# A change to a kernel

A Trainium2 kernel in Tile for eight cores. Each change is traced through the code before it is run; then its result is given, and at the end why.

## The inputs

From the reference program:

~~~python
D_MODEL = 1024
BATCH = 1
SEQ = 512
DEPTH = 1
DEC_BATCH = 1
DEC_SEQ = 256
PAST_LEN = 128
DIL_PAIRS = ((128, 1), (512, 4), (2048, 16))
N_DIL_GROUPS = 3
A_HEADS_PER_GROUP = 4
A_HEADS = N_DIL_GROUPS * A_HEADS_PER_GROUP
A_HEAD_DIM = 64
A_QKV = A_HEADS * A_HEAD_DIM
A_OUT = A_HEADS_PER_GROUP * A_HEAD_DIM
Q_BLOCK = 128
NEG_INF = -1e30
N_REL_BUCKETS = 32
REL_MAX_DISTANCE = 1024
GLA_HEADS = 4
GLA_K_WIDTH = D_MODEL // 2
GLA_V_WIDTH = D_MODEL
GLA_DK = GLA_K_WIDTH // GLA_HEADS
GLA_DV = GLA_V_WIDTH // GLA_HEADS
GATE_RANK = 16
GATE_TAU = 16.0
GLA_CHUNK = 64
N_GROUPS = 4
EXPERTS_PER_GROUP = 8
N_EXPERTS = N_GROUPS * EXPERTS_PER_GROUP
EXPERT_FF = 256
TOP_K_INNER = 2
EPS = 1e-6
SPLITS = (A_QKV, A_QKV, A_QKV, GLA_K_WIDTH, GLA_K_WIDTH, GLA_V_WIDTH, GLA_V_WIDTH, GATE_RANK, GATE_RANK, D_MODEL, D_MODEL)
IN_WIDTH = sum(SPLITS)
kernel_name = 'hybrid_dilated_gla_hmoe_encoder'
_drawn_inputs = setup_float32
def setup_float32(seed: int = 0) -> dict:
    key = jax.random.key(0)
    ks = jax.random.split(key, 24)
    nrm = lambda k, shape, s: jax.random.normal(k, shape, jnp.float32) * s
    L = DEPTH
    return {
        'x_prompt': nrm(ks[0], (BATCH, SEQ, D_MODEL), 1.0),
        'x_sample': nrm(ks[1], (DEC_BATCH, DEC_SEQ, D_MODEL), 1.0),
        'norm_mix': 1.0 + nrm(ks[2], (L, D_MODEL), 0.02),
        'w_in': nrm(ks[3], (L, D_MODEL, IN_WIDTH), D_MODEL ** -0.5),
        'rel_bias': nrm(ks[4], (N_REL_BUCKETS, A_HEADS), 0.5),
        'w_gate_f': nrm(ks[5], (L, GATE_RANK, GLA_K_WIDTH), GATE_RANK ** -0.5),
        'b_gate_f': nrm(ks[6], (L, GLA_K_WIDTH), 0.1),
        'w_gate_b': nrm(ks[7], (L, GATE_RANK, GLA_K_WIDTH), GATE_RANK ** -0.5),
        'b_gate_b': nrm(ks[8], (L, GLA_K_WIDTH), 0.1),
        'gla_norm': 1.0 + nrm(ks[9], (L, GLA_DV), 0.02),
        'w_proj_a': nrm(ks[10], (L, A_OUT, D_MODEL), A_OUT ** -0.5),
        'w_proj_b': nrm(ks[11], (L, GLA_V_WIDTH, D_MODEL), GLA_V_WIDTH ** -0.5),
        'w_out': nrm(ks[12], (L, D_MODEL, D_MODEL), D_MODEL ** -0.5),
        'norm_moe': 1.0 + nrm(ks[13], (L, D_MODEL), 0.02),
        'w_router_group': nrm(ks[14], (L, D_MODEL, N_GROUPS), D_MODEL ** -0.5),
        'b_router_group': nrm(ks[15], (L, N_GROUPS), 0.01),
        'w_router_expert': nrm(ks[16], (L, D_MODEL, N_EXPERTS), D_MODEL ** -0.5),
        'b_router_expert': nrm(ks[17], (L, N_EXPERTS), 0.01),
        'w_exp_gate': nrm(ks[18], (L, N_EXPERTS, D_MODEL, EXPERT_FF), D_MODEL ** -0.5),
        'w_exp_up': nrm(ks[19], (L, N_EXPERTS, D_MODEL, EXPERT_FF), D_MODEL ** -0.5),
        'w_exp_down': nrm(ks[20], (L, N_EXPERTS, EXPERT_FF, D_MODEL), EXPERT_FF ** -0.5),
        'norm_final': 1.0 + nrm(ks[21], (D_MODEL,), 0.02),
    }
def setup_float32(seed=0):
    import zlib
    import numpy as np
    out = dict(_drawn_inputs(seed))
    spreads = {}
    factors = {'gla_norm': 3.179,
     'b_router_group': 53.866,
     'b_router_expert': 10.261,
     'norm_final': 7.541}
    for name, (base, spread) in spreads.items():
        noise = np.random.default_rng([zlib.crc32(name.encode()), seed]).standard_normal(out[name].shape)
        drawn = base * np.exp(spread * noise) if base else spread * noise
        out[name] = __import__('jax').numpy.asarray(drawn.astype(out[name].dtype))
    for name, factor in factors.items():
        out[name] = (out[name] * factor).astype(out[name].dtype)
    return out
def setup_inputs():
    return {k: jnp.asarray(v).astype(jnp.bfloat16) for k, v in setup_float32(0).items()}
~~~

## The kernel

This version passes the check below. Parts that the changes do not touch are left out, as marked.

~~~python
import math
import ml_dtypes
import numpy as np
import concourse.bass as bass
from concourse import mybir
from concourse.libnrt import PhysicalAddress, get_dma_mask_from_physical, logical_to_physical_core_id
from concourse.kernels.custom_comms.mesh import tile_mesh_einops_device as mesh
BF = mybir.dt.bfloat16
F32 = mybir.dt.float32
U16 = mybir.dt.uint16
ACT = mybir.ActivationFunctionType
ALU = mybir.AluOpType
AX = mybir.AxisListType
G8 = [list(range(8))]
EPS = 1e-6
CAP = 12
NSL = 5 * CAP
NEG = -1e30
def input_shard_spec():
    return {}
def t5_buckets(rel):
    nb, me = 16, 8
    ret = (rel > 0).astype(np.int64) * nb
    n = np.abs(rel)
    large = me + (np.log(np.maximum(n, 1) / me) / math.log(1024 / me) * (nb - me)).astype(np.int64)
    large = np.minimum(large, nb - 1)
    return (ret + np.where(n < me, n, large)).astype(np.int32)
def t_local():
    l = np.arange(128)
    return 32 * (l // 32) + 4 * (l % 8) + (l % 32) // 8
def constants():
# ... lines 32 to 37 left out
    one = np.ones((128, 1))
    cf = np.concatenate([(tj <= ti) * 1.0 - (tj <= 63), one, (tj <= 63) * 1.0], 1) / 16
    cb = np.concatenate([(tj >= ti) * 1.0 - (tj >= 64), one, (tj >= 64) * 1.0], 1) / 16
    of = (tj > ti) / 16.0
# ... lines 42 to 61 left out
    iota = np.tile((np.arange(NSL) + 1)[None, :], (96, 1)).astype(bf)
# ... lines 63 to 65 left out
def kernel(tc, ins, outs):
    nc = tc.nc
    cst = {k: nc.inline_tensor(v, name="cst_" + k) for k, v in constants().items()}
    scr = nc.dram_tensor("bias_table", [1, 9 * 256], BF)
    pid = nc.sync.partition_id()
# ... lines 71 to 75 left out
    W = ins["w_in"][0].rearrange("(k p) n -> p k n", p=128)
    sy = nc.sync
    V, S, T, P = nc.vector, nc.scalar, nc.tensor, nc.gpsimd
    with tc.sbuf_pool(name="sb", bufs=1) as sb, tc.sbuf_pool(name="wk", bufs=3) as wk:
        act = {}
        def tables_after(name, *insts):
            ld = S.preload_act_table_set(name)
            for inst in insts:
                tc.add_manual_dep(ld.ins, inst.ins.name, mybir.DependencyInfo(mybir.DependencyClass.NoSync, mybir.DependencyReason.DATA), reason="table order")
            return ld
        def nosync(inst, prev):
            tc.add_manual_dep(inst.ins, prev.ins.name, mybir.DependencyInfo(mybir.DependencyClass.NoSync, mybir.DependencyReason.DATA), reason="order on the engine")
        def bank(pool):
            return lambda shape=(128, 512), dt=F32: pool.tile(list(shape), dt, tag="ps", name="ps")
        pc = [tc.psum_pool(name="ps" + nm, bufs=n) for nm, n in (("f", 2), ("a", 4), ("g", 2))]
        pF, pA, pG = [bank(c.__enter__()) for c in pc]
        def maker(pool):
            return lambda name, shape, dt=BF, tag=None: pool.tile(list(shape), dt, name=name, tag=tag or name)
# ... lines 94 to 125 left out
        def load_x(a):
            src = ins["x_prompt"][0][128 * a:128 * a + 128, :] if a < 4 else ins["x_sample"][0][128 * a - 512:128 * a - 384, :]
            sy.dma_start(out=x[:, a, :], in_=src)
# ... lines 129 to 134 left out
        S.dma_start(out=rela[:], in_=ins["rel_bias"][:, :])
# ... lines 136 to 140 left out
        V.tensor_copy(out=relb[0:32, :].unsqueeze(2), in_=rela[:].rearrange("b (g h) -> b g h", g=3)[:, :, bass.ds(vj, 1)])
        V.memset(gT[:], 0.0)
        V.memset(gT[32:33, :], 1.0)
        def piece(out, col):
            sy.dma_start(out=out, in_=W[:, :, col])
# ... lines 146 to 181 left out
        def chunk(ap, n):
            return ap[:, 128 * n:128 * n + 128]
        p = pG()
        mm = None
        def early(n, prev):
            for _ in range(n):
                m = T.matmul(p[:, 0:128], lhsT=ones[:], rhs=ones[:], start=True, stop=True)
                if prev is not None:
                    nosync(m, prev)
                prev = m
            return prev
        early(44, None)
        exps = []
        for i in range(6):
            junk = wk.tile([128, 1024], BF, name="junk")
# ... lines 197 to 201 left out
        def normalize(i):
            h = wk.tile([128, 1024], BF, name="h")
            V.scalar_tensor_tensor(out=h[:], in0=x[:, i, :], scalar=rst[:, i:i + 1], in1=gmix[:], op0=ALU.mult, op1=ALU.mult)
            pt = pA((128, 8, 128), BF)
            for k in range(8):
                mm = T.transpose(out=pt[:, k, :], in_=h[:, 128 * k:128 * k + 128], identity=perm)
            if i == 0:
                early(20, mm)
            V.tensor_copy(out=hT[:, :, 128 * i:128 * i + 128], in_=pt[:])
        def natural(i):
            pk = pA() if i % 3 == 2 else pF()
            for k in range(8):
                T.matmul(pk[:, 0:224], lhsT=chunk(hT[:, k, :], i), rhs=wkv[:, k, :], start=k == 0, stop=k == 7)
            nosync(S.copy(out=kx[:, 0, i, :], in_=pk[:, 0:96]), exps[4 if i < 2 else 5])
            S.copy(out=vN[:, i, :], in_=pk[:, 96:224])
        tcol = tp("tcol", [128, 18])
        tabs = tp("tabs", [18, 128])
        def bias_tables(_):
            p = pG()
            for b in range(18):
                g = max(0, b // 2 - 6)
                T.matmul(p[:, b:b + 1], lhsT=chot[:, 128 * b:128 * b + 128], rhs=relb[:, g:g + 1], start=True, stop=True)
            V.tensor_copy(out=tcol[:], in_=p[:, 0:18])
            pt = pG((128, 8, 128), BF)
            T.transpose(out=pt[0:18, 0, :], in_=tcol[:], identity=idn)
            V.tensor_copy(out=tabs[:], in_=pt[0:18, 0, :])
            sy.dma_start(out=scr[:, :].rearrange("o (b c) -> (o b) c", b=18), in_=tabs[:])
# ... lines 229 to 231 left out
        TOK = [(0, 512), (512, 256)]
# ... lines 233 to 244 left out
        with tc.collective(replica_groups=G8, shared_outs=[kx[:, 1], qGf[64:128, :], kT[0][32:64, :]], sems=1, stream="x") as cc:
            for arm in tc.SwitchCoreId([mybir.EngineType.Pool], n=128):
# ... lines 247 to 250 left out
                for dap, sap in ((kx[:, 1], kx[:, 0]), (qGf[64:128, :], qGf[0:64, :]), (kT[0][32:64, :], kT[0][0:32, :])):
                    cc.remote_dma(dap, sap, remote_sem=cc.sems[0], pid=dst.pnc, routing_id=dst.rid, dma_engine_mask=get_dma_mask_from_physical(me, to))
                cc.wait_inc(cc.sems[0], 3 * get_dma_mask_from_physical(to, me).bit_count(), acquire=[kx[:, 1], qGf[64:128, :], kT[0][32:64, :]])
        P.tensor_copy(out=v0[:, :, bass.ds(pu * 32, 32)], in_=kx[:, 0, :, 64:96])
        got = P.tensor_copy(out=v0[:, :, bass.ds(32 - pu * 32, 32)], in_=kx[:, 1, :, 64:96])
        def later(out, in_):
            ld = sy.dma_start(out=out, in_=in_)
            tc.add_manual_dep(ld.ins, got.ins.name, mybir.DependencyInfo(mybir.DependencyClass.Sync, mybir.DependencyReason.DATA), reason="after the exchange")
# ... lines 259 to 261 left out
        def hank(out, row, n, dyn):
            base = scr[:, :]
            if dyn:
                win = base[:, bass.ds((row - uu) * 256, 256 * n)]
            else:
                win = base[:, row * 256:row * 256 + 256 * n]
            sy.dma_start(out=out, in_=bass.AP(tensor=win.tensor, offset=win.offset, ap=[[1, 128], [256, n], [1, 128]]))
# ... lines 269 to 279 left out
        V.tensor_copy(out=kG[:], in_=pt[:, 0:6, :])
        lgs = ta_("lgs", [128, 6, 256])
        for c in range(3):
# ... lines 283 to 285 left out
            ab = wk.tile([128, 512], F32, tag="h", name="ab")
# ... lines 287 to 303 left out
        S.copy(out=kT[1][0:64, :], in_=p[0:64, 0:384])
# ... lines 305 to 373 left out
        nmoe = t("nmoe", [96, 1024])
        nfin = t("nfin", [96, 1024])
        tri = t("tri", [97, 96])
        iota = t("iota", [96, NSL])
        m32 = t("m32", [97, 2, 32])
        for k in range(4):
# ... lines 380 to 383 left out
        later(out=nmoe[:], in_=ins["norm_moe"][0:1, :].to_broadcast([96, 1024]))
        later(out=nfin[:], in_=ins["norm_final"].rearrange("(o d) -> o d", o=1).to_broadcast([96, 1024]))
        later(out=tri[:], in_=cst["tri"][:, :])
        later(out=iota[:], in_=cst["iota"][:, :])
# ... lines 388 to 391 left out
        def gate_steps():
            for q, wsel in enumerate((wg[:], wm[:, :, 0, :], wm[:, :, 1, :])):
                for o, n in TOK:
                    p = pF()
                    for k in range(8):
                        T.matmul(p[:, 0:n], lhsT=wsel[:, k, :], rhs=hT[:, k, o:o + n], start=k == 0, stop=k == 7)
                    dst = sE[:, :, 96 * q:96 * q + 64] if o == 0 else sE[:, :, 96 * q + 64:96 * q + 96]
                    sg = wk.tile([128, 512], BF, name="sg")
                    if q == 0:
                        S.activation(out=sg[:, 0:n], in_=p[:, 0:n], func=ACT.Tanh, scale=0.5)
                        og = wk.tile([128, 512], F32, tag="junk", name="og")
                        V.scalar_tensor_tensor(out=og[:, 0:n], in0=sg[:, 0:n], scalar=1.0, in1=p[:, 0:n], op0=ALU.add, op1=ALU.mult)
                        P.tensor_scalar(out=dst, in0=og[:, 0:n].rearrange("p (s f) -> p s f", s=8), scalar1=glan[:, 0:1], scalar2=0.5, op0=ALU.mult, op1=ALU.mult)
                    else:
                        act["tanh"] = S.activation(out=sg[:, 0:n].rearrange("p (b i r) -> p b r i", r=4, i=8), in_=p[:, 0:n].rearrange("p (b r i) -> p b r i", r=4, i=8), func=ACT.Tanh, scale=0.5)
                        P.tensor_copy(out=dst, in_=sg[:, 0:n].rearrange("p (s f) -> p s f", s=8))
                    yield
        def attention_steps(q):
            qs = slice(128 * q, 128 * q + 128)
            if q < 2:
                pairs = [(0, b, kT[0][:, 128 * b:128 * b + 128]) for b in range(4)]
            else:
                pairs = [(0, 4, kT[0][:, 512:640]), (0, 5, kT[0][:, 640:768])]
            pairs += [(g, q, kT[g][:, qs]) for g in (1, 2)]
            npair = len(pairs)
            groups = [(0, 4), (4, npair)] if npair > 4 else [(0, 4)]
            m2 = wk.tile([128, 2], F32, name="m2")
            sc = []
            for gi, (lo, hi) in enumerate(groups):
                p = pA()
                sc.append(p)
# ... lines 423 to 425 left out
                elif lo == 0:
                    bsrc = br[q][:].rearrange("p a (b i) -> p b a i", i=8)
                else:
                    bsrc = bd[:].rearrange("p g c -> p (g c)")
                T.matmul(p[:, 0:w], lhsT=anti, rhs=bsrc, start=True, stop=False, skip_group_check=True)
# ... lines 431 to 433 left out
            nm = wk.tile([128, 1], F32, name="nm")
            if len(groups) > 1:
                V.tensor_scalar(out=nm[:], in0=m2[:, 0:1], scalar1=m2[:, 1:2], scalar2=-1.0, op0=ALU.max, op1=ALU.mult)
            else:
                V.tensor_scalar(out=nm[:], in0=m2[:, 0:1], scalar1=-1.0, scalar2=None, op0=ALU.mult)
            yield
            pr = wk.tile([128, 768], BF, tag="h", name="pr")
            ls = wk.tile([128, 2], F32, name="ls")
            for gi, ((lo, hi), p) in enumerate(zip(groups, sc)):
                act["exp"] = S.activation(out=pr[:, 128 * lo:128 * hi], in_=p[:, 0:128 * (hi - lo)], func=ACT.Exp, bias=nm[:], accum_out=ls[:, gi:gi + 1])
            yield
            if len(groups) > 1:
                V.tensor_tensor(out=ls[:, 0:1], in0=ls[:, 0:1], in1=ls[:, 1:2], op=ALU.add)
            V.reciprocal(out=ls[:, 0:1], in_=ls[:, 0:1])
            V.tensor_scalar(out=pr[:, 0:128 * npair], in0=pr[:, 0:128 * npair], scalar1=ls[:, 0:1], scalar2=None, op0=ALU.mult)
            pt = pA((128, 8, 128), BF)
            for e in range(npair):
                T.transpose(out=pt[:, e, :], in_=pr[:, 128 * e:128 * e + 128], identity=idn)
            pT = wk.tile([128, 768], BF, name="pT")
# ... lines 453 to 455 left out
            for e in range(npair):
                g, kt, _ = pairs[e]
                vv = v0[:, kt, :] if g == 0 else v12[:, g - 1, kt, :]
                T.matmul(po[0:64, 0:128], lhsT=vv, rhs=pT[:, 128 * e:128 * e + 128], start=e == 0, stop=e == npair - 1)
            if q < 2:
                dst = sL[0:64, :, 96:128].rearrange("p s (b w) -> p s b w", b=2)[:, :, :, 8 * q:8 * q + 8]
                S.copy(out=dst, in_=po[0:64, 0:128].rearrange("p (s b i) -> p s b i", s=8, b=2))
            else:
                dst = sL[0:64, :, 128:144].rearrange("p s (h i) -> p h s i", h=2)
                S.copy(out=dst, in_=po[0:64, 0:128].rearrange("p (h s i) -> p h s i", h=2, s=8))
            yield
        qI = ta_("qI", [128, 2, 6, 128])
# ... lines 468 to 470 left out
        def prep_steps():
            pd = pA()
            for n in range(6):
                for d in range(2):
                    T.matmul(pd[:, 12 * d + 2 * n:12 * d + 2 * n + 2], lhsT=lgs[:, n, 128 * d:128 * d + 128], rhs=tric[d][:, 128:130], start=True, stop=True)
            S.activation(out=dec[:].rearrange("p d n c -> p (d n c)"), in_=pd[:, 0:24], func=ACT.Exp)
            for n in range(6):
                p = pG()
# ... lines 479 to 482 left out
                eqo = wk.tile([128, 4, 128], BF, name="eqo")
                eq, eo = eqo[:, 0:2], eqo[:, 2:4]
                ek = wk.tile([128, 2, 128], BF, name="ek")
                S.activation(out=eqo[:].rearrange("p a c -> p (a c)"), in_=p[:], func=ACT.Exp)
                S.activation(out=ek[:].rearrange("p a c -> p (a c)"), in_=p[:, 0:256], func=ACT.Exp, scale=-1.0)
                V.tensor_tensor(out=qI[:, :, n, :], in0=eq, in1=qG[:, n, :].unsqueeze(1).to_broadcast([128, 2, 128]), op=ALU.mult)
                V.tensor_tensor(out=kI[:, :, n, :], in0=ek[:], in1=kG[:, n, :].unsqueeze(1).to_broadcast([128, 2, 128]), op=ALU.mult)
# ... lines 490 to 495 left out
        def state_steps():
            for idxs in ((1,), (2, 3)):
                p = pG()
                blocks = [(idx, d, seq) for idx in idxs for d, seq in chains if idx < len(seq)]
                for e, (idx, d, seq) in enumerate(blocks):
                    T.matmul(p[:, 128 * e:128 * e + 128], lhsT=kO[:, d, seq[idx - 1], :], rhs=vN[:, seq[idx - 1], :], start=True, stop=True)
                for e, (idx, d, seq) in enumerate(blocks):
                    prev, cur = seq[idx - 1], seq[idx]
                    pe_ = p[:, 128 * e:128 * e + 128]
                    if idx == 1:
                        V.tensor_scalar(out=sS[:, d, cur, :], in0=pe_, scalar1=dec[:, d, cur, 1:2], scalar2=None, op0=ALU.mult)
                        if len(seq) > 2:
                            V.tensor_copy(out=st[:, d, cur, :], in_=pe_)
                    else:
                        V.scalar_tensor_tensor(out=st[:, d, cur, :], in0=st[:, d, prev, :], scalar=dec[:, d, prev, 0:1], in1=pe_, op0=ALU.mult, op1=ALU.add)
                for idx, d, seq in blocks:
                    if idx > 1:
# ... lines 513 to 515 left out
        def score_steps():
            for m in range(3):
                p = pG()
                for e in range(2):
                    for d in range(2):
                        n = 2 * m + e
                        T.matmul(p[:, 256 * e + 128 * d:256 * e + 128 * d + 128], lhsT=kI[:, d, n, :], rhs=qI[:, d, n, :], start=True, stop=True)
                pv = p[:].rearrange("p (e d c) -> p e d c", e=2, d=2)
                S.copy(out=ab16[m][:], in_=pv[:, :, 1, :])
                V.copy_predicated(out=ab16[m][:], mask=cmask[:].unsqueeze(1).to_broadcast([128, 2, 128]), data=pv[:, :, 0, :])
                yield
        def out_steps():
            for m in range(3):
                po = pG()
                for e2 in range(2):
                    n = 2 * m + e2
                    mm = [(vN[:, n, :], ab16[m][:, e2, :])]
                    for d in range(2):
                        if (d, n) in has:
                            mm.append((sS[:, d, n, :], qI[:, d, n, :]))
                    for e, (a, b) in enumerate(mm):
                        act["pe"] = T.matmul(po[:, 128 * e2:128 * e2 + 128], lhsT=a, rhs=b, start=e == 0, stop=e == len(mm) - 1)
                if m < 2:
                    dst = sL[:, 4 * m:4 * m + 4, 0:64]
                    S.copy(out=dst, in_=po[:, 0:256].rearrange("p (s f) -> p s f", s=4))
                else:
                    act["last"] = S.copy(out=sL[:, :, 64:96], in_=po[:, 0:256].rearrange("p (s f) -> p s f", s=8))
                yield
        def chain(*gens):
            for g in gens:
                yield from g
        def load_experts(which, dep):
            for g in which:
                e = bass.ds(pid + 8 * g, 1)
                for out, src in ((wgu[g][:, :, 0:256], "w_exp_gate"), (wgu[g][:, :, 256:512], "w_exp_up"), (wd[g][:], "w_exp_down")):
                    ld = sy.dma_start(out=out, in_=ins[src][0][e].rearrange("e (k p) f -> p (e k) f", p=128))
                    if dep is not None:
                        tc.add_manual_dep(ld.ins, dep.ins.name, mybir.DependencyInfo(mybir.DependencyClass.Sync, mybir.DependencyReason.DATA), reason="after the exchange")
        def merge(*gens):
            gens = list(gens)
            while gens:
                for g in list(gens):
                    if next(g, gens) is gens:
                        gens.remove(g)
                yield
        def run(*lanes):
            for _ in merge(*lanes):
                pass
        def every(n, g):
            for _ in g:
                for _ in range(n):
                    yield
        def attention():
            g = [attention_steps(q) for q in range(3)]
            for q in (0, 1, 0, 0, 1, 2, 0, 1, 2, 1, 2, 2):
                next(g[q])
                yield
        def gates_and_router():
            g = gate_steps()
            next(g)
            yield
            yield from router_steps()
            yield from g
        run(attention(), chain(prep_steps(), merge(state_steps(), score_steps()), out_steps()), every(1, gates_and_router()))
        mesh(tc, rE[:], sE[:], rearrange="R p S f -> S p R f", replica_groups=G8)
        mesh(tc, rL[:], sL[:], rearrange="R p S f -> S p R f", replica_groups=G8)
        last_x = router_x()
        pjc.__exit__(None, None, None)
        exc = tc.sbuf_pool(name="ex", bufs=1, side="right", reuse_waits="tile")
        tx = maker(exc.__enter__())
        wgu = [tx("wgu%d" % g, [128, 8, 512]) for g in range(4)]
        wd = [tx("wd%d" % g, [128, 2, 1024]) for g in range(4)]
        for c in reversed(pc):
            c.__exit__(None, None, None)
        ppc = tc.psum_pool(name="pp", bufs=7, reuse_waits="tile")
        ps = bank(ppc.__enter__())
        pwc = tc.psum_pool(name="pw", bufs=1, reuse_waits="tile")
        pw = bank(pwc.__enter__())()
        def warm(n, prev):
            for _ in range(n):
                m = T.matmul(pw[:, 0:512], lhsT=idn, rhs=wo[:, 0, 0:512], start=True, stop=True)
                nosync(m, prev)
                prev = m
        warm(6, last_x)
        atc.__exit__(None, None, None)
        moc = tc.sbuf_pool(name="mo", bufs=1, reuse_waits="tile")
        tm = maker(moc.__enter__())
        tables_after("natural_log_exp_and_others", act["exp"], act["tanh"], act["last"])
        oa = tm("oa", [64, 4, 96])
        for u in range(2):
            src = rL[0:64, :, 96:144].rearrange("p (j u) f -> p u j f", u=2)[:, u]
            d = oa[:].rearrange("p j (b hi w) -> p hi j b w", b=3, hi=2)
            for hi in range(2):
                P.tensor_copy(out=d[:, hi, :, :, 8 * u:8 * u + 8], in_=src.rearrange("p j (b hi i) -> p hi j b i", b=3, hi=2)[:, hi])
        o2 = tm("o2", [128, 8, 96], tag="om")
        first = V.tensor_tensor(out=o2[:], in0=rL[:, :, 0:96], in1=rL[:, :, 0:96], op=ALU.mult)
        load_experts(range(3), first)
        p = ps()
        o2v = o2[:].rearrange("p (j u) f -> p u j f", u=2)
        for u in range(2):
            T.matmul(p[:, 0:384].rearrange("p (j f) -> p j f", j=4), lhsT=ones[:], rhs=o2v[:, u], start=u == 0, stop=u == 1)
        rs = tm("rs", [128, 4, 96], F32)
        S.activation(out=rs[:].rearrange("p a b -> p (a b)"), in_=p[:, 0:384], func=ACT.Ln, scale=1.0 / 256, bias=eps[:])
        S.activation(out=rs[:], in_=rs[:], func=ACT.Exp, scale=-0.5)
        ob = tm("ob", [128, 8, 96])
        obf = tm("obf", [128, 8, 96], F32, tag="ft")
        V.tensor_tensor(out=obf[:], in0=rL[:, :, 0:96], in1=rE[:, :, 0:96], op=ALU.mult)
        obv = ob[:].rearrange("p (j u) f -> p u j f", u=2)
        obfv = obf[:].rearrange("p (j u) f -> p u j f", u=2)
        for u in range(2):
            V.tensor_tensor(out=obv[:, u], in0=obfv[:, u], in1=rs[:], op=ALU.mult)
        mix = tm("mix", [128, 8, 96], tag="om")
        gAB = tm("gAB", [128, 8, 2, 96])
        P.tensor_scalar(out=gAB[:], in0=rE[:, :, 96:288].rearrange("p s (q f) -> p s q f", q=2), scalar1=0.5, scalar2=0.5, op0=ALU.mult, op1=ALU.add)
        def nat(ap):
            return ap.rearrange("p (b r i) -> p b i r", r=4, i=8)
        ta = tm("ta", [128, 8, 96], F32, tag="ft")
        for half in range(2):
            p = ps()
# ... lines 635 to 638 left out
            V.tensor_tensor(out=ta[:, 4 * half:4 * half + 4, :], in0=p[:, 0:384].rearrange("p (a f) -> p a f", a=4), in1=gAB[:, 4 * half:4 * half + 4, 0, :], op=ALU.mult)
        px = [ps(), ps()]
        for h in range(2):
            T.matmul(px[h][0:96, :], lhsT=idn[0:96, 0:96], rhs=xo[:, 512 * h:512 * h + 512], start=True, stop=False)
        for qt in range(4):
            p = ps()
            cs = slice(2 * qt, 2 * qt + 2)
            for c in range(2):
                ct = 2 * qt + c
                for k in (0, 2, 4, 6, 1, 3, 5, 7):
                    T.matmul(p[:, 96 * c:96 * c + 96], lhsT=wpb[:, k, 128 * ct:128 * ct + 128], rhs=nat(ob[:, k, :]), start=k == 0, stop=k == 7)
            tb = wk.tile([128, 2, 96], F32, tag="h", name="tb")
            V.tensor_tensor(out=tb[:], in0=p[:, 0:192].rearrange("p (a f) -> p a f", a=2), in1=gAB[:, cs, 1, :], op=ALU.mult)
            V.tensor_tensor(out=mix[:, cs, :], in0=ta[:, cs, :], in1=tb[:], op=ALU.add)
        x2 = tm("x2", [96, 1024], F32)
        xg = tm("xg", [96, 1024], F32)
        s1h, s1 = tm("s1h", [96, 3], F32), tm("s1", [96, 1], F32)
        for k in range(6):
            for h in range(2):
                T.matmul(px[h][0:96, :], lhsT=mix[:, k, :], rhs=wo[:, k, 512 * h:512 * h + 512], start=False, stop=False)
        for h in range(2):
            for k in (6, 7):
                T.matmul(px[h][0:96, :], lhsT=mix[:, k, :], rhs=wo[:, k, 512 * h:512 * h + 512], start=False, stop=k == 7)
            hs = slice(512 * h, 512 * h + 512)
            jk = wk.tile([96, 512], BF, tag="junk", name="jk")
            S.activation(out=jk[:], in_=px[h][0:96, :], func=ACT.Square, accum_out=s1h[:, h:h + 1])
            V.tensor_copy(out=x2[:, hs], in_=px[h][0:96, :])
            P.tensor_tensor(out=xg[:, hs], in0=x2[:, hs], in1=nmoe[:, hs], op=ALU.mult)
        V.tensor_scalar(out=s1h[:, 2:3], in0=s1h[:, 0:1], scalar1=1.0 / 1024, scalar2=EPS, op0=ALU.mult, op1=ALU.add)
        S.activation(out=s1[:], in_=s1h[:, 1:2], func=ACT.Ln, scale=1.0 / 1024, bias=s1h[:, 2:3])
        S.activation(out=s1[:], in_=s1[:], func=ACT.Exp, scale=-0.5)
        p = ps()
        for k in range(8):
            for h in range(2):
                mm = T.matmul(p[0:96, 0:36], lhsT=mix[:, k, :], rhs=rE[:, k, 288 + 36 * h:324 + 36 * h], start=k == 0 and h == 0, stop=k == 7 and h == 1)
        warm(8, mm)
        lg = tm("lg", [96, 36], F32)
        V.tensor_tensor(out=lg[:], in0=p[0:96, 0:36], in1=rawx[:], op=ALU.add)
        V.scalar_tensor_tensor(out=lg[:], in0=lg[:], scalar=s1[:, 0:1], in1=brt[:], op0=ALU.mult, op1=ALU.add)
        hm = tm("hm", [96, 1024])
        S.activation(out=hm[:], in_=xg[:], func=ACT.Copy, scale=s1[:])
        def f(name, n):
            return t(name, [96, n], F32)
        gm, ng, ge, gs, pen, goh = f("gm", 1), f("ng", 1), f("ge", 4), f("gs", 1), f("pen", 4), f("goh", 4)
        V.reduce_max(out=gm[:], in_=lg[:, 0:4], axis=AX.X)
        V.tensor_scalar(out=pen[:], in0=lg[:, 0:4], scalar1=gm[:, 0:1], scalar2=NEG, op0=ALU.is_lt, op1=ALU.mult)
        P.tensor_scalar(out=ng[:], in0=gm[:], scalar1=-1.0, scalar2=None, op0=ALU.mult)
        S.activation(out=ge[:], in_=lg[:, 0:4], func=ACT.Exp, bias=ng[:], accum_out=gs[:])
        em = tm("em", [96, 32], F32)
        V.tensor_tensor(out=em[:].rearrange("p (g e) -> p g e", g=4), in0=lg[:, 4:36].rearrange("p (g e) -> p g e", g=4), in1=pen[:].unsqueeze(2).to_broadcast([96, 4, 8]), op=ALU.add)
        top = f("top", 8)
        V.max(out=top[:], in_=em[:])
        V.tensor_scalar(out=m32[0:96, :, :], in0=em[:].unsqueeze(1).to_broadcast([96, 2, 32]), scalar1=top[:, 1:2], scalar2=None, op0=ALU.is_ge)
# ... lines 692 to 694 left out
        P.tensor_scalar(out=goh[:], in0=pen[:], scalar1=0.0, scalar2=None, op0=ALU.is_equal)
        gohb = tm("gohb", [96, 4, 128])
        P.tensor_copy(out=gohb[:], in_=goh[:].unsqueeze(2).to_broadcast([96, 4, 128]))
        sl3 = tm("sl3", [96, 3, 4, 8], F32)
        slf = [sl3[:, a].rearrange("p g d -> p (g d)") for a in range(3)]
        red = tm("red", [96, 3, 8], F32)
        mk = m32[0:96, 0, :]
        pcm, prev = f("pcm", 32), p[0:96, 32:64]
        V.tensor_tensor(out=pcm[:], in0=p[0:96, 0:32], in1=mk, op=ALU.mult)
        V.tensor_scalar(out=slf[0], in0=prev, scalar1=-float(CAP), scalar2=0.0, op0=ALU.add, op1=ALU.max)
        V.scalar_tensor_tensor(out=slf[1], in0=prev, scalar=float(CAP), in1=mk, op0=ALU.is_ge, op1=ALU.mult)
        V.scalar_tensor_tensor(out=slf[2], in0=prev, scalar=float(CAP), in1=pcm[:], op0=ALU.is_lt, op1=ALU.mult)
        V.reduce_sum(out=red[:], in_=sl3[:].rearrange("p a g d -> p a d g"), axis=AX.X)
        sp, slot = f("sp", 8), tm("slot", [96, 8])
        V.scalar_tensor_tensor(out=sp[:], in0=red[:, 0, :], scalar=4.0 * CAP + 1, in1=red[:, 1, :], op0=ALU.add, op1=ALU.mult)
        V.tensor_tensor(out=slot[:], in0=sp[:], in1=red[:, 2, :], op=ALU.add)
        Pm = tm("Pm", [96, 8, NSL])
        pm_op = V.tensor_tensor(out=Pm[:], in0=iota[:].unsqueeze(1).to_broadcast([96, 8, NSL]), in1=slot[:].unsqueeze(2).to_broadcast([96, 8, NSL]), op=ALU.is_equal)
        dd, te, w1, w2 = f("dd", 1), f("te", 1), f("w1", 1), f("w2", 1)
        P.tensor_tensor(out=dd[:], in0=top[:, 1:2], in1=top[:, 0:1], op=ALU.subtract)
        router_exp = S.activation(out=te[:], in_=dd[:], func=ACT.Exp)
        sXa, rXa = tm("sXa", [128, 8, 288]), tm("rXa", [128, 8, 288])
        sXb, rXb = tm("sXb", [128, 8, 256]), tm("rXb", [128, 8, 256])
        Pf = Pm[:].rearrange("p c s -> p (c s)")
        P.memset(sXb[:, :, 240:256], 0.0)
        p = ps()
        for g in range(4):
            T.matmul(p[:, 96 * g:96 * g + 96].rearrange("p (c s) -> p c s", c=8), lhsT=gohb[:, g, :], rhs=Pm[:, :, 4 * CAP:NSL], start=True, stop=True)
        V.tensor_copy(out=sXa[:, :, 240:288].rearrange("p c (g s) -> p g c s", g=4), in_=p[:, 0:384].rearrange("p (g c s) -> p g c s", g=4, c=8))
        def part(k, a, b):
            return a[:, :, NSL * k:NSL * k + NSL] if k < 4 else b[:, :, NSL * (k - 4):NSL * (k - 4) + NSL]
        for k in range(8):
            p = ps()
            mm = T.matmul(p[:, 0:8 * NSL], lhsT=hm[:, 128 * k:128 * k + 128], rhs=Pf, start=True, stop=True)
            src = p[:, 0:8 * NSL].rearrange("p (c s) -> p c s", c=8)
            dst = part(k, sXa, sXb)
            if k not in (2, 4, 6):
                S.copy(out=dst, in_=src)
            else:
                masks = V.tensor_copy(out=dst, in_=src)
            if k == 3:
                mesh(tc, rXa[:], sXa[:], rearrange="R p S f -> S p R f", replica_groups=G8)
        mesh(tc, rXb[:], sXb[:], rearrange="R p S f -> S p R f", replica_groups=G8, stream="b")
        xhl = tm("xhl", [96, 2, 1024], tag="xg")
        P.tensor_copy(out=xhl[:, 0, :], in_=x2[:])
        P.tensor_tensor(out=xhl[:, 1, :], in0=x2[:], in1=xhl[:, 0, :], op=ALU.subtract)
        zp = [ps(), ps()]
        for a in range(2):
            for h in range(2):
                T.matmul(zp[h][0:96, :], lhsT=idn[0:96, 0:96], rhs=xhl[:, a, 512 * h:512 * h + 512], start=a == 0, stop=False)
        warm(8, mm)
        nosync(V.scalar_tensor_tensor(out=w1[:], in0=te[:], scalar=1.0, in1=gs[:], op0=ALU.add, op1=ALU.mult), masks)
        V.reciprocal(out=w1[:], in_=w1[:])
        V.tensor_tensor(out=w2[:], in0=te[:], in1=w1[:], op=ALU.mult)
        V.tensor_tensor(out=dd[:], in0=w1[:], in1=w2[:], op=ALU.subtract)
        g32, t32 = tm("g32", [96, 4, 8], F32), f("t32", 32)
        g32f = g32[:].rearrange("p g d -> p (g d)")
        V.tensor_scalar(out=t32[:], in0=em[:], scalar1=top[:, 0:1], scalar2=dd[:, 0:1], op0=ALU.is_equal, op1=ALU.mult)
        V.scalar_tensor_tensor(out=g32f, in0=mk, scalar=w2[:, 0:1], in1=t32[:], op0=ALU.mult, op1=ALU.add)
        gt = f("gt", 8)
        V.reduce_sum(out=gt[:], in_=g32[:].rearrange("p g d -> p d g"), axis=AX.X)
        Pg = tm("Pg", [96, 5, 8, CAP])
        V.tensor_tensor(out=Pg[:].rearrange("p q c s -> p c q s"), in0=Pm[:].rearrange("p c (q s) -> p c q s", q=5), in1=gt[:].unsqueeze(2).unsqueeze(3).to_broadcast([96, 8, 5, CAP]), op=ALU.mult)
        flb = tm("flb", [96, 9])
        fl = f("fl", 1)
        nosync(V.tensor_scalar(out=flb[:, 1:9], in0=slot[:], scalar1=NSL + 0.5, scalar2=None, op0=ALU.is_gt), masks)
        V.reduce_sum(out=fl[:], in_=flb[:, 1:9], axis=AX.X)
        V.tensor_copy(out=flb[:, 0:1], in_=fl[:])
        V.tensor_tensor(out=g32[:], in0=g32[:], in1=flb[:, 1:9].unsqueeze(1).to_broadcast([96, 4, 8]), op=ALU.mult)
        p = ps()
        T.matmul(p[0:1, 0:9], lhsT=ones[0:96, 0:1], rhs=flb[:], start=True, stop=True)
        fli = tm("fli", [1, 9], mybir.dt.int32)
        V.tensor_copy(out=fli[:], in_=p[0:1, 0:9])
        pgT = tm("pgT", [96, 5, 96])
        pt = ps((128, 8, 128), BF)
        for q in range(5):
            mm = T.transpose(out=pt[0:96, q, 0:96], in_=Pg[:, q, :, :].rearrange("p c s -> p (c s)"), identity=idn[0:96, 0:96])
        V.tensor_copy(out=pgT[:], in_=pt[0:96, 0:5, 0:96])
        tables_after("silu_and_others", router_exp)
        ac = tm("ac", [128, 4, 2, 2, 96])
        for g in range(4):
            pg_, pu_ = ps(), ps()
            for pz, c0 in ((pg_, 0), (pu_, 256)):
                for h in range(2):
                    for k in range(8):
                        mv = part(k, rXa, rXb).rearrange("p r (b s) -> p b r s", b=5)[:, g:5:4 - g]
                        mm = T.matmul(pz[:, 192 * h:192 * h + 192].rearrange("p (b r s) -> p b r s", b=2, r=8), lhsT=wgu[g][:, k, c0 + 128 * h:c0 + 128 * h + 128], rhs=mv, start=k == 0, stop=k == 7)
            if g == 0:
                load_experts((3,), mm)
            sl = wk.tile([128, 2, 2, 96], BF, name="sl")
            silu = S.activation(out=sl[:].rearrange("p h b c -> p (h b c)"), in_=pg_[:, 0:384], func=ACT.Silu)
            msk = rXa[:, :, 240 + CAP * g:240 + CAP * g + CAP]
            for h in range(2):
                sv = sl[:, h, 1, :].rearrange("p (r s) -> p r s", r=8)
                P.tensor_tensor(out=sv, in0=sv, in1=msk, op=ALU.mult)
            V.tensor_tensor(out=ac[:, g].rearrange("p h b c -> p (h b c)"), in0=pu_[:, 0:384], in1=sl[:].rearrange("p h b c -> p (h b c)"), op=ALU.mult)
        tables_after("natural_log_exp_and_others", silu)
        sY, rY = tm("sY", [96, 5, 1024]), tm("rY", [96, 5, 1024])
        for q in range(5):
            for half in range(2):
                p = ps()
                mm = [(q, h) for h in range(2)] if q < 4 else [(g, h) for g in range(4) for h in range(2)]
                for e, (g, h) in enumerate(mm):
                    lm = T.matmul(p[0:96, :], lhsT=ac[:, g, h, 0 if q < 4 else 1, :], rhs=wd[g][:, h, 512 * half:512 * half + 512], start=e == 0, stop=e == len(mm) - 1)
                if half:
                    S.copy(out=sY[:, q, 512:1024], in_=p[0:96, :])
                else:
                    V.tensor_copy(out=sY[:, q, 0:512], in_=p[0:96, :])
            if q == 3:
                mesh(tc, rY[:, 0:4, :], sY[:, 0:4, :], rearrange="R (S p) q f -> S (R p) q f", replica_groups=G8)
        mesh(tc, rY[:, 4:5, :], sY[:, 4:5, :], rearrange="R (S p) q f -> S (R p) q f", replica_groups=G8, stream="b")
        exc.__exit__(None, None, None)
        evc = tc.sbuf_pool(name="evp", bufs=1, side="right", reuse_waits="tile")
        te = maker(evc.__enter__())
        ev = [te("ev%d" % q, [96, 8, 256]) for q in range(4)]
        wf = te("wf", [128, 8, 512])
        wfd = te("wfd", [128, 2, 1024])
        hmF = te("hmF", [128, 8, 96])
        fs = te("fs", [96, 256], F32)
        fa = te("fa", [96, 256])
        faT = te("faT", [128, 2, 96])
        _, (over,) = nc.values_load_multi_w_load_instructions(fli[0:1, 0:1], min_val=0, max_val=192)
        with tc.If(over > 0):
            pt = ps((128, 8, 128), BF)
            for k in range(8):
                T.transpose(out=pt[:, k, 0:96], in_=hm[:, 128 * k:128 * k + 128], identity=idn[0:96, 0:96])
            V.tensor_copy(out=hmF[:], in_=pt[:, :, 0:96])
            _, ovd = nc.values_load_multi_w_load_instructions(fli[0:1, 1:9], min_val=0, max_val=96)
            for d in range(8):
                with tc.If(ovd[d] > 0):
                    for g in range(4):
# ... lines 826 to 830 left out
                        for k in range(8):
                            T.matmul(p[0:96, :], lhsT=hmF[:, k, :], rhs=wf[:, k, :], start=k == 0, stop=k == 7)
                        V.tensor_scalar(out=fs[:], in0=p[0:96, 0:256], scalar1=-1.0, scalar2=80.0, op0=ALU.mult, op1=ALU.min)
                        S.activation(out=fs[:], in_=fs[:], func=ACT.Exp)
                        V.tensor_scalar(out=fs[:], in0=fs[:], scalar1=1.0, scalar2=None, op0=ALU.add)
                        V.reciprocal(out=fs[:], in_=fs[:])
                        V.tensor_tensor(out=fs[:], in0=p[0:96, 0:256], in1=fs[:], op=ALU.mult)
                        V.scalar_tensor_tensor(out=fa[:], in0=p[0:96, 256:512], scalar=g32[:, e // 8, e % 8:e % 8 + 1], in1=fs[:], op0=ALU.mult, op1=ALU.mult)
                        pt = ps((128, 8, 128), BF)
                        for h in range(2):
                            T.transpose(out=pt[:, h, 0:96], in_=fa[:, 128 * h:128 * h + 128], identity=idn[0:96, 0:96])
                        V.tensor_copy(out=faT[:], in_=pt[:, 0:2, 0:96])
                        for half in range(2):
                            for h in range(2):
                                T.matmul(zp[half][0:96, :], lhsT=faT[:, h, :], rhs=wfd[:, h, 512 * half:512 * half + 512], start=False, stop=False)
        for q in range(5):
            for h in range(2):
                T.matmul(zp[h][0:96, :], lhsT=pgT[:, q, :], rhs=rY[:, q, 512 * h:512 * h + 512], start=False, stop=q == 4)
        fin = wk.tile([96, 2, 512], BF, tag="h", name="fin")
        for q in range(4):
            V.memset(ev[q][:], 0.0)
        q1h, q1, zg = te("q1h", [96, 3], F32), te("q1", [96, 1], F32), te("zg", [96, 512], F32)
        for h in range(2):
            jk = wk.tile([96, 512], BF, tag="junk", name="jk")
            S.activation(out=jk[:], in_=zp[h][0:96, :], func=ACT.Square, accum_out=q1h[:, h:h + 1])
        V.tensor_scalar(out=q1h[:, 2:3], in0=q1h[:, 0:1], scalar1=1.0 / 1024, scalar2=EPS, op0=ALU.mult, op1=ALU.add)
        V.tensor_tensor(out=zg[:], in0=zp[1][0:96, :], in1=nfin[:, 512:1024], op=ALU.mult)
        S.activation(out=q1[:], in_=q1h[:, 1:2], func=ACT.Ln, scale=1.0 / 1024, bias=q1h[:, 2:3])
        S.activation(out=q1[:], in_=q1[:], func=ACT.Exp, scale=-0.5)
        V.scalar_tensor_tensor(out=fin[:, 0, :], in0=zp[0][0:96, :], scalar=q1[:, 0:1], in1=nfin[:, 0:512], op0=ALU.mult, op1=ALU.mult)
        S.activation(out=fin[:, 1, :], in_=zg[:], func=ACT.Copy, scale=q1[:])
        with tc.collective(replica_groups=G8, shared_outs=[e[:] for e in ev], sems=4) as cc:
            for arm in tc.SwitchCoreId([mybir.EngineType.Pool], n=128):
                rank = arm.logical % 8
                to = logical_to_physical_core_id(arm.logical - rank, 0)
                dst = PhysicalAddress.from_phys(to)
                masks = [get_dma_mask_from_physical(logical_to_physical_core_id(arm.logical - rank + q, 0), to) for q in range(8)]
                for q in range(4):
                    cc.remote_dma(ev[q][:, rank, :], fin[:, q // 2, 256 * (q % 2):256 * (q % 2) + 256], remote_sem=cc.sems[q], pid=dst.pnc, routing_id=dst.rid, dma_engine_mask=masks[rank])
                    if rank == 0:
                        cc.wait_inc(cc.sems[q], sum(m.bit_count() for m in masks), acquire=[ev[q][:]])
        for q in range(4):
            hs = slice(256 * q, 256 * q + 256)
            sy.dma_start(out=outs[0][0][:, hs].rearrange("(r p) d -> p r d", r=8), in_=ev[q][0:64])
            S.dma_start(out=outs[1][0][:, hs].rearrange("(r p) d -> p r d", r=8), in_=ev[q][64:96])
        evc.__exit__(None, None, None)
        moc.__exit__(None, None, None)
        pwc.__exit__(None, None, None)
        ppc.__exit__(None, None, None)
~~~

## The check

Each version is built for the chip and then run in the instruction-level simulator with its race detector on. The run must end, and the outputs must be finite and agree with the reference within bounds. A version can fail by a data race, a semaphore race, a deadlock, NaN or inf, wrong values, a read of memory that it has not written, or a refusal by the build. The simulator fills memory that was never written with NaN and refuses most reads of bytes that still belong to an earlier tile. Tile gives a tile its slot at its first write; tiles of one tag take their slots in the order in which the code first writes them, while other ready work may be reordered; a deadlock over slots is found when the kernel is built. The race detector takes semaphore waits and drains, with what follows from them, as order. Queue order serves between TensorE's matmuls and transposes, except in the row-tile case below; on another engine it does not order a compute instruction's write after an earlier compute instruction's read, whatever the distance. It also counts as data races, when nothing orders them, two engines on one PSUM bank and 32-partition quadrant, reads included; two matmuls from different row tiles of one tiling mode into one bank and quadrant; and two Pool instructions in which different Q7 cores both read or both write the same 16 partitions, the cores being counted from each operand's start partition. A wait on an engine's compute instruction covers its earlier compute instructions. Most reads of SBUF or PSUM bytes last written under another tensor's name are refused, padding included.

## Change 1, to the kernel above

~~~diff
--- before.py
+++ after.py
@@ -662,9 +662,12 @@
             hs = slice(512 * h, 512 * h + 512)
             jk = wk.tile([96, 512], BF, tag="junk", name="jk")
             S.activation(out=jk[:], in_=px[h][0:96, :], func=ACT.Square, accum_out=s1h[:, h:h + 1])
-            V.tensor_copy(out=x2[:, hs], in_=px[h][0:96, :])
+            cp = V.tensor_copy(out=x2[:, hs], in_=px[h][0:96, :])
+            if h == 0:
+                es = V.tensor_scalar(out=s1h[:, 2:3], in0=s1h[:, 0:1], scalar1=1.0 / 1024, scalar2=EPS, op0=ALU.mult, op1=ALU.add)
+            else:
+                nosync(cp, es)
             P.tensor_tensor(out=xg[:, hs], in0=x2[:, hs], in1=nmoe[:, hs], op=ALU.mult)
-        V.tensor_scalar(out=s1h[:, 2:3], in0=s1h[:, 0:1], scalar1=1.0 / 1024, scalar2=EPS, op0=ALU.mult, op1=ALU.add)
         S.activation(out=s1[:], in_=s1h[:, 1:2], func=ACT.Ln, scale=1.0 / 1024, bias=s1h[:, 2:3])
         S.activation(out=s1[:], in_=s1[:], func=ACT.Exp, scale=-0.5)
         p = ps()
@@ -713,28 +716,34 @@
         dd, te, w1, w2 = f("dd", 1), f("te", 1), f("w1", 1), f("w2", 1)
         P.tensor_tensor(out=dd[:], in0=top[:, 1:2], in1=top[:, 0:1], op=ALU.subtract)
         router_exp = S.activation(out=te[:], in_=dd[:], func=ACT.Exp)
-        sXa, rXa = tm("sXa", [128, 8, 288]), tm("rXa", [128, 8, 288])
-        sXb, rXb = tm("sXb", [128, 8, 256]), tm("rXb", [128, 8, 256])
+        sX = [tm("sX%d" % e, [128, 8, n]) for e, n in enumerate((168, 192, 192))]
+        rX = [tm("rX%d" % e, [128, 8, n]) for e, n in enumerate((168, 192, 192))]
+        for e in (1, 2):
+            P.memset(sX[e][:, :, 180:192], 0.0)
         Pf = Pm[:].rearrange("p c s -> p (c s)")
-        P.memset(sXb[:, :, 240:256], 0.0)
         p = ps()
         for g in range(4):
             T.matmul(p[:, 96 * g:96 * g + 96].rearrange("p (c s) -> p c s", c=8), lhsT=gohb[:, g, :], rhs=Pm[:, :, 4 * CAP:NSL], start=True, stop=True)
-        V.tensor_copy(out=sXa[:, :, 240:288].rearrange("p c (g s) -> p g c s", g=4), in_=p[:, 0:384].rearrange("p (g c s) -> p g c s", g=4, c=8))
-        def part(k, a, b):
-            return a[:, :, NSL * k:NSL * k + NSL] if k < 4 else b[:, :, NSL * (k - 4):NSL * (k - 4) + NSL]
+        V.tensor_copy(out=sX[0][:, :, 120:168].rearrange("p c (g s) -> p g c s", g=4), in_=p[:, 0:384].rearrange("p (g c s) -> p g c s", g=4, c=8))
+        def part(k, z):
+            e, k = (0, k) if k < 2 else (1, k - 2) if k < 5 else (2, k - 5)
+            return z[e][:, :, NSL * k:NSL * k + NSL]
+        def ship(e, **kw):
+            mesh(tc, rX[e][:], sX[e][:], rearrange="R p S f -> S p R f", replica_groups=G8, **kw)
         for k in range(8):
             p = ps()
             mm = T.matmul(p[:, 0:8 * NSL], lhsT=hm[:, 128 * k:128 * k + 128], rhs=Pf, start=True, stop=True)
             src = p[:, 0:8 * NSL].rearrange("p (c s) -> p c s", c=8)
-            dst = part(k, sXa, sXb)
+            dst = part(k, sX)
             if k not in (2, 4, 6):
                 S.copy(out=dst, in_=src)
             else:
                 masks = V.tensor_copy(out=dst, in_=src)
-            if k == 3:
-                mesh(tc, rXa[:], sXa[:], rearrange="R p S f -> S p R f", replica_groups=G8)
-        mesh(tc, rXb[:], sXb[:], rearrange="R p S f -> S p R f", replica_groups=G8, stream="b")
+            if k == 1:
+                ship(0)
+            if k == 4:
+                ship(1, stream="b")
+        ship(2, stream="c")
         xhl = tm("xhl", [96, 2, 1024], tag="xg")
         P.tensor_copy(out=xhl[:, 0, :], in_=x2[:])
         P.tensor_tensor(out=xhl[:, 1, :], in0=x2[:], in1=xhl[:, 0, :], op=ALU.subtract)
@@ -777,13 +786,13 @@
             for pz, c0 in ((pg_, 0), (pu_, 256)):
                 for h in range(2):
                     for k in range(8):
-                        mv = part(k, rXa, rXb).rearrange("p r (b s) -> p b r s", b=5)[:, g:5:4 - g]
+                        mv = part(k, rX).rearrange("p r (b s) -> p b r s", b=5)[:, g:5:4 - g]
                         mm = T.matmul(pz[:, 192 * h:192 * h + 192].rearrange("p (b r s) -> p b r s", b=2, r=8), lhsT=wgu[g][:, k, c0 + 128 * h:c0 + 128 * h + 128], rhs=mv, start=k == 0, stop=k == 7)
             if g == 0:
                 load_experts((3,), mm)
             sl = wk.tile([128, 2, 2, 96], BF, name="sl")
             silu = S.activation(out=sl[:].rearrange("p h b c -> p (h b c)"), in_=pg_[:, 0:384], func=ACT.Silu)
-            msk = rXa[:, :, 240 + CAP * g:240 + CAP * g + CAP]
+            msk = rX[0][:, :, 120 + CAP * g:120 + CAP * g + CAP]
             for h in range(2):
                 sv = sl[:, h, 1, :].rearrange("p (r s) -> p r s", r=8)
                 P.tensor_tensor(out=sv, in0=sv, in1=msk, op=ALU.mult)
@@ -846,7 +855,7 @@
         for q in range(5):
             for h in range(2):
                 T.matmul(zp[h][0:96, :], lhsT=pgT[:, q, :], rhs=rY[:, q, 512 * h:512 * h + 512], start=False, stop=q == 4)
-        fin = wk.tile([96, 2, 512], BF, tag="h", name="fin")
+        fin = [te("fin%d" % e, [96, 2, 256]) for e in range(2)]
         for q in range(4):
             V.memset(ev[q][:], 0.0)
         q1h, q1, zg = te("q1h", [96, 3], F32), te("q1", [96, 1], F32), te("zg", [96, 512], F32)
@@ -857,19 +866,21 @@
         V.tensor_tensor(out=zg[:], in0=zp[1][0:96, :], in1=nfin[:, 512:1024], op=ALU.mult)
         S.activation(out=q1[:], in_=q1h[:, 1:2], func=ACT.Ln, scale=1.0 / 1024, bias=q1h[:, 2:3])
         S.activation(out=q1[:], in_=q1[:], func=ACT.Exp, scale=-0.5)
-        V.scalar_tensor_tensor(out=fin[:, 0, :], in0=zp[0][0:96, :], scalar=q1[:, 0:1], in1=nfin[:, 0:512], op0=ALU.mult, op1=ALU.mult)
-        S.activation(out=fin[:, 1, :], in_=zg[:], func=ACT.Copy, scale=q1[:])
+        for e in range(2):
+            es = slice(256 * e, 256 * e + 256)
+            V.scalar_tensor_tensor(out=fin[e][:, 0, :], in0=zp[0][0:96, es], scalar=q1[:, 0:1], in1=nfin[:, es], op0=ALU.mult, op1=ALU.mult)
+            S.activation(out=fin[e][:, 1, :], in_=zg[:, es], func=ACT.Copy, scale=q1[:])
         with tc.collective(replica_groups=G8, shared_outs=[e[:] for e in ev], sems=4) as cc:
             for arm in tc.SwitchCoreId([mybir.EngineType.Pool], n=128):
                 rank = arm.logical % 8
                 to = logical_to_physical_core_id(arm.logical - rank, 0)
                 dst = PhysicalAddress.from_phys(to)
                 masks = [get_dma_mask_from_physical(logical_to_physical_core_id(arm.logical - rank + q, 0), to) for q in range(8)]
-                for q in range(4):
-                    cc.remote_dma(ev[q][:, rank, :], fin[:, q // 2, 256 * (q % 2):256 * (q % 2) + 256], remote_sem=cc.sems[q], pid=dst.pnc, routing_id=dst.rid, dma_engine_mask=masks[rank])
+                for q in (0, 2, 1, 3):
+                    cc.remote_dma(ev[q][:, rank, :], fin[q % 2][:, q // 2, :], remote_sem=cc.sems[q], pid=dst.pnc, routing_id=dst.rid, dma_engine_mask=masks[rank])
                     if rank == 0:
                         cc.wait_inc(cc.sems[q], sum(m.bit_count() for m in masks), acquire=[ev[q][:]])
-        for q in range(4):
+        for q in (0, 2, 1, 3):
             hs = slice(256 * q, 256 * q + 256)
             sy.dma_start(out=outs[0][0][:, hs].rearrange("(r p) d -> p r d", r=8), in_=ev[q][0:64])
             S.dma_start(out=outs[1][0][:, hs].rearrange("(r p) d -> p r d", r=8), in_=ev[q][64:96])
~~~

### Trace

1. Hunks in order.
 - Residual norm: `es`, writing `s1h[:, 2:3]`, moves into the `h == 0` trip, and `nosync(cp, es)` orders the second copy behind it.
 - Dispatch buffers: `sXa/rXa` (288) and `sXb/rXb` (256) become `sX[0..2]/rX[0..2]` of 168, 192 and 192 columns. There are two pad memsets, and three `ship` calls on the default stream, "b" and "c".
 - Experts: `part(k, rX)` and `msk` index the new tiles.
 - Final: `fin` leaves `wk` tag "h" for two `evp` tiles `fin0`, `fin1` of [96,2,256]. The two writes become four, and the send and output loops run q = 0, 2, 1, 3.

2. Does `es` read a finished value, and can the new edge close a cycle? Trip h=0: ScalarE Square writes `s1h[:, 0:1]`, VectorE copies `px[0]` to `x2[:, 0:512]`, then `es` reads column 0 and writes column 2. Tile tracks the ScalarE write to VectorE read. Trip h=1: Square writes column 1, and `cp` waits in order for `es`. `es` needs only the first Square, which needs only the `px[0]` group ended by `stop=k == 7`. Nothing there needs the second `cp`, so there is no cycle.

3. Column 1 (ScalarE) and column 2 (VectorE) of `s1h` may be written at the same time, in different bytes. The consumer `S.activation(out=s1[:], in_=s1h[:, 1:2], ... bias=s1h[:, 2:3])` still stands after both. Could Square and `cp` meet in bank `px[1]`? They are two tracked accesses of one PSUM tile on two engines, and Tile serializes a same-bank pair within a tensor. The edge only delays `cp`.

4. Are all bytes of the send tiles written before shipping? `part` gives k=0,1 to tile 0 at 0 and 60; k=2,3,4 to tile 1 at 0, 60, 120; k=5,6,7 to tile 2 at 0, 60, 120.
 - Tile 0: columns 0:120 from ScalarE copies, 120:168 from `V.tensor_copy(out=sX[0][:, :, 120:168]...)`, 4·12 = 48 columns. `ship(0)` follows k=1, so the tile is full.
 - Tile 1: k=2 VectorE, k=3 ScalarE, k=4 VectorE, plus `P.memset(sX[e][:, :, 180:192], 0.0)`. It ships after k=4, full.
 - Tile 2: k=5 ScalarE, k=6 VectorE, k=7 ScalarE, plus the memset. It ships after the loop, full.
 The two memsets write different tiles and both start at partition 0, so each Q7 core keeps its own 16 partitions.

5. Do readers use the new layout? For g=0, k=3: `part` returns `rX[1][:, :, 60:120]`; b=5 gives s=12, and `0:5:4` picks blocks 0 and 4. For g=3, `3:5:1` picks 3 and 4. The operand is [128, 2, 8, 12], matching the output `(b r s)` of 192. Its partition comes from dim 0 only, and the r step of 168 or 192 stays inside the row. For g=3, `msk` is 156:168, the last 12 columns of tile 0, written by the sender in order `(g s)`. No use of `sXa`, `rXa`, `sXb` or `rXb` remains in printed lines.

6. Could three exchanges race or block? Each has its own source and destination tile, so no bytes are shared. Every core issues the three in one common order. A Pool wait on one core is met by what precedes the same wait in that order on every other core, so even a fully serial Pool finishes. "b" is next used for `rY[:, 4:5, :]`, which depends on expert results from all three `rX`. "c" is used once; "x" shows that a stream name beyond "b" is accepted. Rows of 336 and 384 bytes lie below the 512 that the Trainium skill, DMA: Bandwidth & Descriptors, gives for line rate. That page ties it to speed, and `sL`, 144 columns or 288 bytes, already goes through `mesh`.

7. PSUM slots: the loop still takes one `ps()` per k in the same sequence, with the same `masks` (k=6) and `mm` (k=7). `ship` takes none. The 7-slot order is unchanged.

8. Space. Dispatch: 8·2·(168+192+192) = 8832 against 8·2·544 = 8704, so 256 bytes more over send and receive; the whole total cannot be formed from printed lines. `evp`: ev 16384, wf 8192, wfd 4096, hmF 1536, fs 1024, fa 512, faT 384, zg 2048, fin 2048 and small statistics, near 36.3 KB. `exc` held 4·8192 + 4·4096 = 49152 on that side, so `fin` fits. Tag "h" only loses a user.

9. Is `te` still the router tile at `fin = [te("fin%d" % e, ...)]`? `te = maker(evc.__enter__())` comes earlier, after the last `te[:]` read in `w2`, so it is the pool maker. `es` is rebound to a slice only after its instruction use ended.

10. Are the final values in place? `fin[e][:, 0, :]` takes `zp[0][0:96, 256e:256e+256]`; `fin[e][:, 1, :]` takes `zg` at the same columns, meaning 512+256e. The send reads `fin[q % 2][:, q // 2, :]`: q=0 columns 0:256, q=2 512:768, q=1 256:512, q=3 768:1024. Output `hs` is 256q, so all four agree. The VectorE form has one PSUM tensor input, `zp[0]`; the ScalarE form has SBUF input and an fp32 [96,1] scale. Both halves are written before any send of them. The bytes of `fin0`/`fin1` come from `exc`, whose expert matmuls precede through `reuse_waits="tile"`.

11. Do the reordered semaphores hang? Each core increments `cc.sems[q]` once for its own q, and rank 0 waits on the same q for the sum of masks. On rank 0 the Pool order is send 0, wait 0, send 2, wait 2, send 1, wait 1, send 3, wait 3. Its own share of each wait is sent just before, and other ranks have no `wait_inc` in their arms. The SP and ScalarE output loops follow 0, 2, 1, 3, in step with the arrivals. The counts use one semaphore per q, so the new order cannot let another quarter's increments meet a wait.

12. Attention_steps, constants, out_steps, prep_steps and state_steps are partly left out, router_steps and router_x wholly; none prints a name this change removes.

13. Weighing: no fault is found. The riskiest new access is the mesh read of `sX[1]` and `sX[2]` padding, closed by `P.memset(sX[e][:, :, 180:192], 0.0)`. Next is the strided `fin` send, closed by the index match in step 10. What remains open is the 256-byte growth against an unprinted total and the extra stream. The forecast is that it passes.

Verdict before the run: it passes the check (chance of passing: 86 in 100).

### Result

The version passed the check.

## Why change 1 passed

A near version failed with a semaphore race:

~~~text
concourse.bass_interp.WorkerRaceCondition: Worker process crashed during simulation: 1 (exit code 1), 2 (exit code 1), 3 (exit code 1), 4 (exit code 1), 5 (exit code 1), 6 (exit code 1), 7 (exit code 1), 8 (exit code 1)
Worker 1 raised bass_rust.SemaphoreRace: core 6 (I-1927) increments semaphore 255:monotonic_255 from 18 to 20 and is ordered neither after Pool's earlier waits for it nor after every update those waits counted: on hardware it may be what one of them saw instead.
(The other workers' errors are in this exception's `raised`, and on stderr.)
~~~

From that version to this one:

~~~diff
--- before.py
+++ after.py
@@ -744,5 +744,5 @@
             if k == 4:
                 ship(1, stream="b")
-        ship(2, stream="x")
+        ship(2, stream="c")
         xhl = tm("xhl", [96, 2, 1024], tag="xg")
         P.tensor_copy(out=xhl[:, 0, :], in_=x2[:])
~~~

The easiest place to break was the stream of the third dispatch exchange. `ship(2, stream="c")` puts the increments of `rX[2]` on a stream that no other printed line names. The near version wrote `ship(2, stream="x")`, and `stream="x"` already belongs to the earlier collective on `kx[:, 1]`, `qGf[64:128, :]` and `kT[0][32:64, :]`, whose `cc.wait_inc(cc.sems[0], 3 * ...)` announces a count that later accesses, such as Pool's `got`, wait for.

The message says core 6 raised `monotonic_255` from 18 to 20, ordered neither after Pool's earlier waits for it nor after every update those waits counted. The rule, from the message, is that a reused semaphore needs one of those two orders. The stream is the only difference between the versions, so reuse of the "x" semaphore is the cause. The pair is not named; likely the wait is one that Pool made for the early exchange. A data push of `rX[2]` is ordered behind every peer's `got` by the printed lines, since `v0` feeds `sL`, and `hm` needs `rL` from every peer. The increment may therefore be a signal inside `mesh`.

"c" shares no printed wait. Default and "b" are reused and passed; what orders them probably lies inside `mesh`, which is not printed.

The trace in hindsight. The forecast was right. Step 6 decided it, but only partly: it treated "x" as proof that a further stream name is accepted, and for "c" noted only "used once". It asked about bytes and blocking. For the reuse of "b" it gave only the sender's own data dependence, and never asked whether the new increments are ordered after the receivers' earlier waits or after the updates those waits counted.

Step 11 is false in "On rank 0 the Pool order is send 0, wait 0": here `wait_inc` on `cc.sems[q]`, without block_collective, executes nothing, so Pool runs four sends and later accesses of `ev[q]` wait. It is also false in "Each core increments `cc.sems[q]` once for its own q": every core sends all four quarters to rank 0, and the announced count for each q is the sum of the masks' bit counts over the eight cores. Step 12 counts `out_steps` as partly left out, though it is printed without a mark.

Step 6 also rested on left-out lines for the width of `sL`. The pass settles step 13's two doubts, the 256 extra bytes and the added stream, for the build and simulator; a chip was not run.

To carry over. When a change adds an exchange or moves one to a named stream, find every earlier use of that stream and check that each peer's new increments are ordered after the earlier waits or after all the updates they counted.
